# A change to a kernel

A Trainium2 kernel in Tile. Each change is traced through the code before it is run; then its result is given, and at the end why.

## The inputs

From the reference program:

~~~python
D_MODEL = 2048
BATCH = 1
SEQ = 512
DEPTH = 1
HEAD_DIM = 64
RWKV_WIDTH = 3 * D_MODEL // 8
POOL_WIDTH = D_MODEL // 4
SB_WIDTH = D_MODEL - RWKV_WIDTH - POOL_WIDTH
D_MIX = RWKV_WIDTH + POOL_WIDTH + SB_WIDTH
RWKV_HEADS = RWKV_WIDTH // HEAD_DIM
SB_HEADS = SB_WIDTH // HEAD_DIM
DECAY_RANK = 64
ICLR_RANK = 64
POOL_WINDOWS = (2, 4, 8, 16)
POOL_GROUPS = len(POOL_WINDOWS)
POOL_GROUP_WIDTH = POOL_WIDTH // POOL_GROUPS
SB_BLOCK = 128
RMS_EPS = 1e-6
GN_EPS = 64e-5
A_COLS = 4 * RWKV_WIDTH + DECAY_RANK + ICLR_RANK
B_COLS = 2 * POOL_WIDTH
C_COLS = 4 * SB_WIDTH
IN_COLS = A_COLS + B_COLS + C_COLS
kernel_name = "hymba_rwkv7_pool_stickbreak"
_first_inputs = setup_inputs
_narrow_inputs = setup_inputs
~~~

The reference program's inputs, by name, type and shape:

~~~text
x: float32 [1, 512, 2048]
norm_g: float32 [1, 2048]
w_in: float32 [1, 2048, 7296]
mu_a: float32 [1, 3200]
w_up: float32 [1, 64, 768]
w0: float32 [1, 768]
a_up: float32 [1, 64, 768]
a0: float32 [1, 768]
k_k: float32 [1, 768]
k_a: float32 [1, 768]
r_k: float32 [1, 12, 64]
gn_g: float32 [1, 768]
gn_b: float32 [1, 768]
pool_w: float32 [1, 4, 128, 128]
pool_scale: float32 [1, 512]
qn_g: float32 [1, 64]
kn_g: float32 [1, 64]
w_out: float32 [1, 2048, 2048]
~~~

## The kernel

This version passes the check below. Parts that the changes do not touch are left out, as marked.

~~~python
import math
from contextlib import ExitStack, contextmanager
import concourse.bass as bass
import concourse.tile as tile
from concourse import mybir
from concourse._compat import with_exitstack
F32 = mybir.dt.float32
F32R = mybir.dt.float32r
AF = mybir.ActivationFunctionType
ALU = mybir.AluOpType
P = 128
D = 2048
T = 512
HD = 64
C = 64
NC_ = T // C
KT = D // P
NPAIR = 6
NPOOL = 4
WINDOWS = (2, 4, 8, 16)
RMS_EPS = 1e-6
GN_EPS = 64e-5
V_G = 0
V_MU = 16
V_W0 = 41
V_A0 = 47
V_KK = 53
V_KA = 59
V_RK = 65
V_GNG = 71
V_GNB = 77
V_PS = 83
V_QN = 87
V_KN = 88
NV = 89
K_ID = 0
K_ONE = 128
K_STRICT = 256
K_INCL = 320
K_ICNT = 384
K_UNIT = 448
NK = 449
NFIRST = 3
BANKS = {"pj": 2, "g": 3, "c": 2, "y": 1}
MARGIN = 2.5
TIGHT = 0.5
AHEAD = 300
EVACUATE = 25
DL = 4.0
SCAN = 150
TP = 15
def tile_order():
    tiles = [("wdad", 0)]
    for p in range(NPAIR):
        tiles += [("k", p), ("r", p)] if p == 0 else []
        tiles += [("cq", p), ("ck", p), ("cv", p), ("cg", p)]
        tiles += [("k", p + 1), ("r", p + 1)] if p + 1 < NPAIR else []
        tiles += [("v", p), ("ga", p)]
    for g in range(NPOOL):
        tiles += [("pu", g), ("pg", g)]
    return tiles
def tile_column(kind, i):
    rw, dec, pool = 768, 64, 512
    a_cols = 4 * rw + 2 * dec
    base = {
        "r": 0, "k": rw, "v": 2 * rw, "ga": 3 * rw, "wdad": 4 * rw,
        "pu": a_cols, "pg": a_cols + pool,
        "cq": a_cols + 2 * pool, "ck": a_cols + 2 * pool + rw,
        "cv": a_cols + 2 * pool + 2 * rw, "cg": a_cols + 2 * pool + 3 * rw,
    }[kind]
    return base + i * P
TILES = tile_order()
TILE_INDEX = {t: n for n, t in enumerate(TILES)}
MU_TILES = [t for t in TILES if t[0] in ("wdad", "k", "r", "v", "ga")]
MU_INDEX = {t: n for n, t in enumerate(MU_TILES)}
Y_TILE = {("a", i): i for i in range(6)} | {("b", i): 6 + i for i in range(4)} | {("c", i): 10 + i for i in range(6)}
Y_ORDER = [0, 1, 2, 3, 4, 10, 11, 12, 13, 14, 6, 7, 8, 9, 5, 15]
class Pace:
    def __init__(self):
        self.now = 0.0
        self.ready = {}
        self.read = {}
        self.busy = {"dve": [], "act": [], "pool": []}
        self.slots = {}
        self.queue = 0.0
        self.urgent = False
    @staticmethod
    def key(a):
        return a.tensor.name if hasattr(a, "tensor") else a.name
    @staticmethod
    def free(a):
        n = 1
        for e in a.shape[1:]:
            n *= e
        return n
    def place(self, eng, at, cost):
        q = self.busy[eng]
        i, t = 0, at
        for i, (b, e) in enumerate(q):
            if e <= t:
# ... lines 101 to 123 left out
    def record(self, eng, f, out, ins):
        at = self.now
        for a in ins:
            at = max(at, self.ready.get(self.key(a), 0.0))
        if self.urgent:
            end = at + 0.9 + self.cost(eng, f, out, ins)
        else:
            end = self.place(eng, at, self.cost(eng, f, out, ins))
        self.ready[self.key(out)] = end + 0.12
        for a in ins:
            k = self.key(a)
            self.read[k] = max(self.read.get(k, 0.0), end)
    def matmul(self, out, lhsT, rhs):
        n = self.free(rhs)
        m = self.free(lhsT)
        if rhs.dtype == F32R:
            c = max(n / 2400.0 + 0.010, 0.19 * m / 128)
        else:
            c = max(4 * max(n, 64) / 2400.0, 0.214 if m > 64 else 0.1) * (0.6 if m <= 64 or rhs.shape[0] <= 64 else 1.0)
        self.now += c + 0.004
        self.ready[self.key(out)] = self.now + 0.28
    def transfer(self, out, src):
        at = max(self.now, self.ready.get(self.key(src), 0.0))
        if at < self.now + 1.0:
            at = self.queue = max(at, self.queue) + 0.45
        self.ready[self.key(out)] = at + DL
    def bank(self, tag, bufs, nm):
        q = self.slots.setdefault(tag, [])
        if len(q) >= bufs:
            q.remove(min(q, key=lambda k: self.read.get(k, 1e9)))
        q.append(nm)
    def bank_at(self, tag, bufs):
        q = self.slots.get(tag, [])
        if len(q) < bufs:
            return 0.0
        return min(self.read.get(k, 1e9) for k in q)
class Timed:
    def __init__(self, engine, eng, pace):
        self.engine, self.eng, self.pace = engine, eng, pace
    def __getattr__(self, f):
        call = getattr(self.engine, f)
        if f == "preload_act_table_set":
            return call
        def issue(*args, **kw):
            aps = [a for a in list(args) + list(kw.values()) if hasattr(a, "shape")]
            out = kw["out"] if "out" in kw else args[0]
            ins = [a for a in aps if a is not out]
            if f != "memset":
                self.pace.record(self.eng, f, out, ins)
            return call(*args, **kw)
        return issue
@with_exitstack
def hybrid_trunk_kernel(ctx: ExitStack, tc: tile.TileContext, x, xT, w_in, w_out, vecs, consts, up_w, pool_w, out):
# ... lines 177 to 180 left out
    def dma(out, in_, queue=nc.sync):
        pace.transfer(out, in_)
        queue.dma_start(out=out, in_=in_)
    cp = ctx.enter_context(tc.tile_pool(name="cp", bufs=1))
    hp = ctx.enter_context(tc.tile_pool(name="hp", bufs=1))
    wp = ctx.enter_context(tc.tile_pool(name="wp", bufs=2))
    yp = ctx.enter_context(tc.tile_pool(name="yp", bufs=1))
    rp = ctx.enter_context(tc.tile_pool(name="rp", bufs=1))
    ap = ctx.enter_context(tc.tile_pool(name="ap", bufs=1))
    tp = ctx.enter_context(tc.tile_pool(name="tp", bufs=TP))
    dr = ctx.enter_context(tc.tile_pool(name="dr", bufs=2, space=bass.MemoryType.DRAM))
    ps = ctx.enter_context(tc.tile_pool(name="ps", bufs=1, space=bass.MemoryType.PSUM))
    uid = [0]
    def name(s):
        uid[0] += 1
        return f"{s}_{uid[0]}"
    TW = T + 16
    def tmpr(s="tr"):
        return tp.tile([P, TW], F32R, tag="t", name=name(s))[:, 0:T]
    def tmp(s="t", cols=T):
        return tp.tile([P, TW], F32, tag="t", name=name(s))[:, 0:cols]
    def bank(tag, s):
        t = ps.tile([P, 512], F32, tag=tag, bufs=BANKS[tag], name=name(s))
        pace.bank(tag, BANKS[tag], Pace.key(t))
        return t
    def pj():
        return bank("pj", "pj")
    def gb(s="g"):
        return bank("g", s)
    def cb(s="c"):
        return bank("c", s)
    vec = cp.tile([P, NV], F32, name="vec")
    dma(out=vec, in_=vecs)
    kon = cp.tile([P, NK], F32, name="kon")
    ident = kon[:, K_ID:K_ID + P]
    bone = kon[:, K_ONE:K_ONE + P]
    strict = kon[:, K_STRICT:K_STRICT + C]
    incl = kon[:, K_INCL:K_INCL + C]
    unit = kon[:, K_UNIT:K_UNIT + 1]
    ones_c = cp.tile([P, P], F32, name="ones_c")
    dve.memset(ones_c, 1.0)
    bone_r = cp.tile([P, P], F32R, name="bone_r")
    bmean_r = cp.tile([P, P], F32R, name="bmean_r")
    fresh = cp.tile([P, T], F32, name="fresh")
    pool.memset(fresh, 1.0)
    pool.memset(fresh[:, 0:T:C], 0.0)
    biases = cp.tile([P, 4], F32, name="biases")
    for i, b in enumerate((RMS_EPS, GN_EPS, -0.5, 0.0)):
        dve.memset(biases[:, i:i + 1], b)
    eps_rms, eps_gn, neg_half = biases[:, 0:1], biases[:, 1:2], biases[:, 2:3]
    nvec = cp.tile([P, 20], F32, name="nvec")
    def load_constants():
        dma(out=kon, in_=consts)
        dve.tensor_copy(out=bone_r, in_=bone)
        dve.tensor_scalar(bmean_r, bone, 1.0 / HD, None, ALU.mult)
        dve.tensor_scalar(nvec[:, 0:12], vec[:, V_W0:V_W0 + 12], -1.0, None, ALU.mult)
        dve.tensor_scalar(nvec[:, 13:19], vec[:, V_KA:V_KA + 6], -1.0, 1.0, ALU.mult, ALU.add)
        dve.tensor_scalar(nvec[:, 12:13], vec[:, V_QN:V_QN + 1], HD ** -0.5, None, ALU.mult)
    amr_flats = [rp.tile([P, NC_ * 4 * C], F32, tag=f"amr{i}", name=f"amr{i}") for i in range(2)]
    amrs = [a.rearrange("p (c a t) -> p c a t", c=NC_, a=4) for a in amr_flats]
    lt_flats = [rp.tile([P, NC_ * 2 * C], F32, tag=f"lt{i}", name=f"lt{i}") for i in range(2)]
    lts = [a.rearrange("p (c h t) -> p c h t", c=NC_, h=2) for a in lt_flats]
    hh = [hp.tile([P, T], F32R, tag=f"hh{k}", name=f"hh{k}") for k in range(KT)]
    hl = [hp.tile([P, T], F32R, tag=f"hl{k}", name=f"hl{k}") for k in range(KT)]
    rstd = cp.tile([P, T], F32, name="rstd")
    xsum = cp.tile([P, 2, 4], F32, name="xsum")
    warm = ps.tile([P, 512], F32, tag="pj", bufs=BANKS["pj"], name="warm")
    for _ in range(11):
        pe.matmul(warm[:, 0:P], ones_c, ones_c, start=True, stop=True)
    xk = []
    raw0 = {}
    KQ = 4
    for pl, tag, parts in ((ap, "q2", 1), (ap, "k2", 1), (ap, "w30", 1), (rp, "bk", 2), (rp, "bkt", 2), (rp, "rx", 2),
                           (rp, "uv", 2), (None, "amr", 3), (ap, "w20", 1), (ap, "w21", 1)):
        if pl is None:
            xt = amr_flats[1][:, 0:parts * T].rearrange("p (k t) -> p k t", k=parts)
        else:
            xt = pl.tile([P, parts, T], F32, tag=tag, bufs=2 if tag in ("bk", "rx") else 1, name=name("x"))
        k = len(xk)
        dma(out=xt, in_=xT[k:k + parts].rearrange("k p t -> p k t"))
        xk += [xt[:, i, :] for i in range(parts)]
        for n in range(NFIRST if len(xk) > 2 else 1):
            j = n if len(xk) > 2 else len(xk) - 1
            kq = 0 if len(xk) < 4 else (len(xk) - 1) // KQ
            if (kq, j) not in raw0:
                raw0[kq, j] = tmp("fr")
                dma(out=raw0[kq, j], in_=w_in[j, :, kq * KQ * P:(kq + 1) * KQ * P])
    def load_h(k):
        g = vec[:, V_G + k:V_G + k + 1]
        act.activation(hh[k], xk[k], AF.Copy, scale=g)
        dve.scalar_tensor_tensor(hl[k], xk[k], g, hh[k].bitcast(F32), ALU.mult, ALU.subtract)
    def row_sums():
        for i in range(8):
            xs = lt_flats[i % 2]
            dma(out=xs, in_=x[(i // 2) * P:(i // 2 + 1) * P, (i % 2) * (D // 2):(i % 2 + 1) * (D // 2)])
            act.activation(xs, xs, AF.Square, accum_out=xsum[:, i % 2, i // 2:i // 2 + 1])
    def newton_rsqrt(ms, eps, bias, t=None):
        y0 = tmp("y0")
        act.activation(y0, ms, AF.Ln, bias=bias)
        act.activation(y0, y0, AF.Exp, scale=-0.5)
        t = tmp("nt") if t is None else t
        act.activation(t, y0, AF.Square)
        dve.scalar_tensor_tensor(t, ms, eps, t, ALU.add, ALU.mult)
        act.activation(t, t, AF.Copy, scale=-0.5, bias=1.5)
        return y0, t
    def emit_rstd():
        rt = cp.tile([P, 3, 4], F32, name="rt")
        ms, y0, t = rt[:, 0, :], rt[:, 1, :], rt[:, 2, :]
        dve.tensor_tensor(ms, xsum[:, 0, :], xsum[:, 1, :], ALU.add)
        dve.tensor_scalar(ms, ms, 1.0 / D, RMS_EPS, ALU.mult, ALU.add)
        act.activation(y0, ms, AF.Ln)
        act.activation(y0, y0, AF.Exp, scale=-0.5)
        dve.tensor_tensor(t, y0, y0, ALU.mult)
        dve.tensor_tensor(t, ms, t, ALU.mult)
        dve.tensor_scalar(t, t, -0.5, 1.5, ALU.mult, ALU.add)
        dve.tensor_tensor(y0, y0, t, ALU.mult)
        dg = tmp("dg")
        for i in range(4):
            dve.tensor_scalar(dg[:, i * P:(i + 1) * P], ident, y0[:, i:i + 1], None, ALU.mult)
        rb = gb("rb")
        pe.matmul(rb, ones_c, dg, start=True, stop=True)
        dve.tensor_copy(out=rstd, in_=rb)
    tasks = []
    def mm(o, lhsT, rhs, start=True, stop=True):
        pe.matmul(o, lhsT, rhs, start=start, stop=stop)
        pace.matmul(o, lhsT, rhs)
    def transpose(o, src):
        pe.transpose(o, src, ident)
        pace.now += 0.11
        pace.ready[Pace.key(o)] = pace.now + 0.28
    def need(*tiles, tag=None, margin=MARGIN):
        def at():
            t = max([pace.ready.get(Pace.key(a), 0.0) for a in tiles] + [0.0])
            return margin + (max(t, pace.bank_at(tag, BANKS[tag])) if tag else t)
        return at
    def need2(*tiles):
        def at():
            q = pace.slots.get("g", [])
            t = max([pace.ready.get(Pace.key(a), 0.0) for a in tiles] + [0.0])
            free = sorted([pace.read.get(k, 1e9) for k in q] + [0.0] * (BANKS["g"] - len(q)))
            return MARGIN + max(t, free[1])
        return at
    @contextmanager
    def urgent():
        with tc.high_priority(offset=SCAN):
            pace.urgent = True
            yield
            pace.urgent = False
    def soon(*tiles):
        return need(*tiles, margin=-1.5)
    def spawn(gen):
        tasks.append([gen, lambda: 0.0])
    def pump(force=False):
        for t in list(tasks):
            while t in tasks and (force or t[1]() <= pace.now):
                try:
                    t[1] = next(t[0])
                except StopIteration:
                    tasks.remove(t)
                    break
                if t[1] is None:
                    t[1] = lambda: 0.0
                    break
    got = {}
    def split(src):
        h = tmpr("sh")[:, 0:src.shape[-1]]
        l = tmpr("sl")[:, 0:src.shape[-1]]
        act.copy(out=h, in_=src)
        dve.tensor_tensor(l, src, h.bitcast(F32), ALU.subtract)
        return h, l
    def block_sum(o, blocks, parts):
        mm(o, blocks, parts[0], True, False)
        mm(o, blocks, parts[1], False, True)
    HK = KT // 2
    def split_weights(src):
        raw = wp.tile([P, HK * P], F32, tag="raw", bufs=2, name=name("raw"))
        dma(out=raw, in_=src)
        wh = wp.tile([P, HK * P], F32R, tag="wh", name=name("wh"))
        wl = wp.tile([P, HK * P], F32R, tag="wl", name=name("wl"))
        act.copy(out=wh, in_=raw)
        dve.tensor_tensor(wl, raw, wh.bitcast(F32), ALU.subtract)
        return wh, wl
    def three(out_ps, ah, al, bh, bl, first, last):
        mm(out_ps, ah, bh, first, False)
        pump()
        mm(out_ps, ah, bl, False, False)
        pump()
        mm(out_ps, al, bh, False, last)
        pump()
    stream = []
    for n in range(NFIRST, len(TILES)):
        for half in range(2):
# ... lines 373 to 378 left out
    def fetch(i):
        if i < len(stream) and i not in fetched:
            with tc.high_priority(offset=AHEAD if i > 1 else 60):
                fetched[i] = split_weights(stream[i])
    def weights(i):
        fetch(i)
        fetch(i + 1)
        return fetched.pop(i)
    def project(n):
        o = pj()
        for half in range(2):
            wh, wl = weights(2 * (n - NFIRST) + half)
            for j in range(HK):
                k = half * HK + j
                sl = slice(j * P, (j + 1) * P)
                three(o, wh[:, sl], wl[:, sl], hh[k], hl[k], k == 0, k == KT - 1)
        return o
    def scaled(o):
        u = tmp("u")
        with tc.high_priority(offset=EVACUATE):
            dve.tensor_tensor(u, o, rstd, ALU.mult)
        return u
    def shifted(o, n, dst=None):
        mu = vec[:, V_MU + MU_INDEX[TILES[n]]:V_MU + MU_INDEX[TILES[n]] + 1]
        u = tmp("u", T + 1)
        pool.memset(u[:, 0:1], 0.0)
        with tc.high_priority(offset=EVACUATE):
            dve.tensor_tensor(u[:, 1:], o, rstd, ALU.mult)
        d = tmp("d")
        pool.tensor_tensor(d, u[:, :T], u[:, 1:], ALU.subtract)
        s = dst if dst is not None else d
        dve.scalar_tensor_tensor(s, d, mu, u[:, 1:], ALU.mult, ALU.add)
        return s
    def sigmoid(src, bias=None, post=None):
        e = tmp("e")
        if bias is None:
            act.activation(e, src, AF.Exp, scale=-1.0)
        else:
            act.activation(e, src, AF.Exp, scale=-1.0, bias=bias)
        pool.tensor_scalar(e, e, 1e18, None, ALU.min)
        act.activation(e, e, AF.Ln, bias=1.0)
        if post is None:
            act.activation(e, e, AF.Exp, scale=-1.0)
        else:
            act.activation(e, e, AF.Exp, scale=-1.0, bias=post)
        return e
    yt = {}
    yd = {}
    def ytile(branch, i):
        n = Y_TILE[(branch, i)]
        yt[n] = yp.tile([P, T], F32, tag=f"y{branch}{i % 2}", name=f"y{n}")
        return yt[n]
    def put_away(branch, i):
        n = Y_TILE[(branch, i)]
        if n not in Y_ORDER[-2:]:
            yd[n] = dr.tile([P, T], F32, tag=f"y{n}", bufs=1, name=f"yd{n}")
            dma(out=yd[n], in_=yt.pop(n))
    def scratch(tag, s):
        return yp.tile([P, T], F32, tag=tag, name=name(s))
    def silu_into(dst, src):
        s = sigmoid(src)
        pool.tensor_tensor(dst, src, s, ALU.mult)
    wd2 = cp.tile([P, T], F32R, name="wd2")
    ad2 = cp.tile([P, T], F32R, name="ad2")
    lo, hi = slice(0, HD), slice(HD, P)
    quad = ((0, lo, hi), (1, hi, lo))
    B = 32
    def rwkv(p):
        col = lambda v: vec[:, v + p:v + p + 1]
        amr_flat, amr, lt = amr_flats[p % 2], amrs[p % 2], lts[p % 2]
        while ("k", p) not in got or (p > 0 and not done.get(("mid", p - 1))):
            yield None
        ks = got.pop(("k", p))
        up = tmp("up", 2 * P)
        dma(out=up, in_=up_w[p])
        uph, upl = split(up)
        sq = tmp("sq")
        act.activation(sq, ks, AF.Square, scale=col(V_KK))
        sqp = split(sq)
        yield need(uph, upl, wd2, tag="g")
        dec = gb("dec")
        mm(dec, uph[:, 0:P], wd2, True, False)
        mm(dec, upl[:, 0:P], wd2, False, True)
        lam = sigmoid(dec, bias=nvec[:, p:p + 1], post=neg_half)
        yield need(ad2, tag="g")
        av = gb("av")
        mm(av, uph[:, P:2 * P], ad2, True, False)
        mm(av, upl[:, P:2 * P], ad2, False, True)
        a = sigmoid(av, bias=nvec[:, 6 + p:7 + p])
        yield need(*sqp, tag="g")
        ss = gb("ss")
        block_sum(ss, bone_r, sqp)
        rn = sq
# ... lines 472 to 475 left out
        c = tmp("c")
        dve.tensor_tensor_scan(c, fresh, lam, 0.0, ALU.mult, ALU.add)
        e = tmp("E", NC_ * (C + 1)).rearrange("p (c t) -> p c t", c=NC_)
        pool.memset(e[:, :, 0:1], 1.0)
        c3 = c.rearrange("p (c t) -> p c t", t=C)
        act.activation(e[:, :, 1:], c3, AF.Exp, scale=-1.0)
# ... lines 482 to 484 left out
        ec = rp.tile([P, NC_], F32, tag="ec", bufs=2, name=name("ec"))
        pool.tensor_copy(out=ec, in_=e[:, :, C])
        yield soon(rn)
        kkn = rn
# ... lines 489 to 491 left out
        dve.tensor_tensor(ba, kkn, a, ALU.mult)
        ba3 = ba.rearrange("p (c t) -> p c t", t=C)
        kp = a
        act.activation(a, a, AF.Identity, scale=col(V_KA), bias=nvec[:, 13 + p:14 + p])
        dve.tensor_tensor(kp, a, ks, ALU.mult)
        kp3 = kp.rearrange("p (c t) -> p c t", t=C)
        while p > 1 and not done.get(("rwkv", p - 2)):
            yield None
        bk = rp.tile([P, NC_, 2, C], F32, tag="bk", bufs=2, name=name("bk"))
        for h, s, other in quad:
            dve.scalar_tensor_tensor(bk[s, :, h, :], ba3[s], -1.0, ei3[s], ALU.mult, ALU.mult)
            dve.tensor_tensor(bk[s, :, 1 - h, :], kp3[s], ei3[s], ALU.mult)
            dve.tensor_tensor(amr[s, :, h, :], kk3[s], e[s, :, 0:C], ALU.mult)
        while ("r", p) not in got:
            yield None
        rs = got.pop(("r", p))
        r3 = rs.rearrange("p (c t) -> p c t", t=C)
        dve.tensor_tensor(amr[lo, :, 2, :], r3[lo], e[lo, :, 1:], ALU.mult)
        pool.tensor_tensor(amr[hi, :, 3, :], r3[hi], e[hi, :, 1:], ALU.mult)
        m1 = tmp("m1")
        bv = scratch(f"bv{p % 2}", "bv")
        dve.scalar_tensor_tensor(m1, rs, col(V_RK), kp, ALU.mult, ALU.mult)
        yield soon(rs)
        rx = rp.tile([P, NC_, 2, C], F32, tag="rx", bufs=2, name=name("rx"))
        ms = strict.rearrange("p (o t) -> p o t", o=1)
        mi = incl.rearrange("p (o t) -> p o t", o=1)
        for half in range(2):
            cs = slice(4 * half, 4 * half + 4)
            yield need2(*([amr_flat, bk] if half == 0 else []))
            gs = [gb("gm"), gb("gm")]
            for j in range(4):
                cc = 4 * half + j
                for h, s, other in quad:
                    mm(gs[h][:, j * P:(j + 1) * P], bk[s, cc, :, :], amr[s, cc, h:4:2, :])
            for h, s, other in quad:
                g4 = gs[h].rearrange("p (c a t) -> p c a t", c=4, a=2)
                dve.tensor_tensor(lt[s, cs, h, :], g4[s, :, 0, :], ms[s].to_broadcast([HD, 4, C]), ALU.mult)
                dve.tensor_tensor(amr[other, cs, h, :], g4[other, :, 0, :], ms[other].to_broadcast([HD, 4, C]), ALU.mult)
                dve.tensor_tensor(rx[:, cs, h, :], g4[:, :, 1, :], mi.to_broadcast([P, 4, C]), ALU.mult)
        s1 = dr.tile([32, B, B], F32, tag="s1", name=name("s1"))
        s2 = dr.tile([32, B, B], F32, tag="s2", name=name("s2"))
        s1v = s1.rearrange("(c h b) s t -> s c h b t", h=2, b=2)
        s2v = s2.rearrange("(c h b) s t -> s c h b t", h=2, b=2)
        for h in range(2):
            for b in range(2):
                r0 = h * HD + b * B
                dma(out=s1v[:, :, h, b, :], in_=lt[r0:r0 + B, :, h, b * B:(b + 1) * B])
        m1p = split(m1)
        yield need(*m1p, tag="g")
        bn = gb("bn")
        block_sum(bn, bone_r, m1p)
        act.copy(out=bv, in_=bn)
        nblk = rp.tile([P, B, B], F32, tag="bk", bufs=2, name=name("nblk"))
        xblk = tmp("xblk", 8 * B).rearrange("p (i t) -> p i t", t=B)
        s1r = s1.rearrange("k (i g) t -> g k i t", g=4)
        s2r = s2.rearrange("k (i g) t -> g k i t", g=4)
        for r in range(4):
            dma(out=nblk[r * B:(r + 1) * B], in_=s1)
        dma(out=xblk, in_=s1r)
        yield soon(xblk)
        pr = tmp("pr")
        for j in range(1, B - 1):
            m = B - 1 - j
            ni = (j + 3) // 4
            prv = pr[:, :ni * m].rearrange("p (s t) -> p s t", t=m)
            dve.tensor_tensor(prv, xblk[:, 0:ni, j:j + 1].to_broadcast([P, ni, m]),
                              nblk[:, j:j + 1, j + 1:B].to_broadcast([P, ni, m]), ALU.mult)
            dve.tensor_tensor(xblk[:, 0:ni, j + 1:B], xblk[:, 0:ni, j + 1:B], prv, ALU.add)
            if j % 6 == 0:
                yield soon(xblk)
        for r in range(4):
            dve.memset(xblk.rearrange("p i t -> p (i t)")[r * B:(r + 1) * B, r:8 * B:B + 4], 1.0)
        dma(out=s2r, in_=xblk)
        for h in range(2):
            for b in range(2):
                r0 = h * HD + b * B
                dma(out=lt[r0:r0 + B, :, h, b * B:(b + 1) * B], in_=s2v[:, :, h, b, :])
        yield soon(lt)
        xt = tmp("xt", NC_ * B)
        xt3 = xt.rearrange("p (c t) -> p c t", t=B)
        for h in range(2):
            dve.transpose(xt3[h * HD:h * HD + B], lt[h * HD:h * HD + B, :, h, 0:B])
        yield need(xt, tag="g")
        q1 = gb("q1")
        w1 = tmp("w1", NC_ * B)
        for cc in range(NC_):
            for h in range(2):
                r0 = h * HD
                mm(q1[r0 + B:r0 + 2 * B, cc * B:(cc + 1) * B], lt[r0:r0 + B, cc, h, B:C], xt3[r0:r0 + B, cc, :])
        for h in range(2):
            r0 = h * HD + B
            dve.tensor_copy(out=w1[r0:r0 + B, :], in_=q1[r0:r0 + B, :NC_ * B])
        yield need(w1, tag="g")
        q2 = gb("q2")
        for cc in range(NC_):
            for h in range(2):
                r0 = h * HD
                mm(q2[r0:r0 + B, cc * B:(cc + 1) * B], w1[r0 + B:r0 + C, cc * B:(cc + 1) * B], lt[r0 + B:r0 + C, cc, h, B:C])
        for h in range(2):
            r0 = h * HD
            dve.tensor_copy(out=lt[r0:r0 + B, :, h, B:C], in_=q2[r0:r0 + B, :NC_ * B].rearrange("p (c t) -> p c t", t=B))
        done[("mid", p)] = True
        while p > 0 and not done.get(("rwkv", p - 1)):
            yield None
        bkt = rp.tile([P, NC_, P], F32, tag="bkt", name=name("bkt"))
        for half in range(2):
            yield need(bk, tag="g")
            tr = gb("tr")
            for j in range(4):
                transpose(tr[:, j * P:(j + 1) * P], bk[:, 4 * half + j, :, :])
            act.copy(out=bkt[:, 4 * half:4 * half + 4, :], in_=tr.rearrange("p (c t) -> p c t", c=4))
        while ("v", p) not in got:
            yield None
        vs = got.pop(("v", p))
        dve.tensor_tensor(bv, bv, vs, ALU.mult)
        uv = rp.tile([P, NC_, 2, C], F32, tag="uv", name=name("uv"))
        yield need(vs, tag="g")
        vt = gb("vt")
        for j in range(4):
            transpose(vt[:, j * P:(j + 1) * P], vs[:, j * P:(j + 1) * P])
        vt4 = vt.rearrange("p (c h v) -> p c h v", c=4, h=2)
        for h, dst in ((0, hi), (1, lo)):
            for par, src in ((0, lo), (1, hi)):
                act.copy(out=uv[dst, par::2, h, :], in_=vt4[src, :, h, :])
        y = scratch("yc", "yc")
        for h, s, o in quad:
            pool.memset(uv[s, 0, h, :], 0.0)
        for cc in range(NC_):
            last = cc + 1 == NC_
            yield need(amr_flat, uv, tag="c", margin=TIGHT)
            wus = cb("wus")
            wps, ups, sps = wus[:, 0:P], wus[:, P:P + C], wus[:, 2 * P:3 * P]
            mm(wps, amr[:, cc, 0:2, :], uv[:, cc, :, :])
            wsb = rp.tile([P, C], F32, tag="wsb", bufs=2, name=name("wsb"))
            with urgent():
                dve.tensor_copy(out=wsb[lo, :], in_=wps[lo, 0:C])
                dve.tensor_copy(out=wsb[hi, :], in_=wps[hi, C:P])
                if not last:
                    se = rp.tile([P, C], F32, tag="se", bufs=2, name=name("se"))
                    for h, s, o in quad:
                        pool.tensor_scalar(se[s, :], uv[s, cc, h, :], ec[s, cc:cc + 1], None, ALU.mult)
            yield need(wsb, lt, tag="y" if cc % 4 == 0 else None, margin=TIGHT)
            mm(ups, lt[:, cc, :, :], wsb)
            if cc % 4 == 0:
                ybank = bank("y", "y")
            yps = ybank[:, (cc % 4) * P:(cc % 4 + 1) * P]
            mm(yps, uv[:, cc, :, :], amr[:, cc, 2:4, :], True, False)
            with urgent():
                dve.tensor_copy(out=uv[lo, cc, 0, :], in_=ups[lo, :])
                dve.tensor_copy(out=uv[hi, cc, 1, :], in_=ups[hi, :])
            yield need(uv, margin=TIGHT + 0.1)
            if not last:
                mm(sps, bkt[:, cc, :], uv[:, cc, :, :])
                with urgent():
                    for h, s, o in quad:
                        dve.scalar_tensor_tensor(uv[s, cc + 1, h, :], sps[s, h * C:(h + 1) * C], ec[s, cc:cc + 1], se[s, :], ALU.mult, ALU.add)
            mm(yps, uv[:, cc, :, :], rx[:, cc, :, :], False, True)
            if cc % 4 == 3:
                y4 = ybank.rearrange("p (c h t) -> p c h t", c=4, h=2)
                yo = y[:, (cc - 3) * C:(cc + 1) * C].rearrange("p (c t) -> p c t", t=C)
                for h, s, o in quad:
                    act.copy(out=yo[s], in_=y4[s, :, h, :])
        done[("rwkv", p)] = True
        yp2 = split(y)
        yield need(*yp2, tag="g")
        mu = gb("mu")
        block_sum(mu, bmean_r, yp2)
        dve.tensor_tensor(y, y, mu, ALU.subtract)
        sq = tmp("sq")
        act.activation(sq, y, AF.Square)
        sqp = split(sq)
        yield need(*sqp, tag="g")
        var = gb("var")
        block_sum(var, bmean_r, sqp)
        act.activation(sq, var, AF.Ln, bias=eps_gn)
        act.activation(sq, sq, AF.Exp, scale=-0.5)
        dve.scalar_tensor_tensor(y, y, col(V_GNG), sq, ALU.mult, ALU.mult)
        dve.scalar_tensor_tensor(y, y, col(V_GNB), bv, ALU.add, ALU.add)
        gate = yt[Y_TILE[("a", p)]]
        dve.tensor_tensor(gate, y, gate, ALU.mult)
        put_away("a", p)
        done[("gn", p)] = True
    def attention(p):
        qk = []
        for kind, gain, slot in (("cq", nvec[:, 12:13], "aq"), ("ck", vec[:, V_KN:V_KN + 1], "ak")):
            while (kind, p) not in got:
                yield None
            raw = got.pop((kind, p))
            dst = scratch(slot, kind)
            sq = tmp("qs")
            act.activation(sq, raw, AF.Square)
            sqp = split(sq)
            yield need(*sqp, tag="g")
            ms = gb("qm")
            block_sum(ms, bmean_r, sqp)
            y0, t = newton_rsqrt(ms, RMS_EPS, eps_rms, sq)
# ... lines 688 to 690 left out
        q, k = qk
        yield need(q, k)
        kr = tmpr("kr")
        act.copy(out=kr, in_=k)
        klo = tmpr("klo")
        dve.tensor_tensor(klo, k, kr.bitcast(F32), ALU.subtract)
        head = []
        for h in range(2):
            s = slice(h * HD, (h + 1) * HD)
            other = hi if h == 0 else lo
            q2 = ap.tile([P, T], F32R, tag="q2", name=name("q2"))
            k2 = ap.tile([P, T], F32R, tag="k2", name=name("k2"))
# ... lines 703 to 706 left out
            kl2 = ap.tile([P, T], F32R, tag="kl2", name=name("kl2"))
# ... lines 708 to 710 left out
            for segs, width in ((((3, 0),), 512), (((2, 0), (0, 384)), 512), (((1, 0),), 256)):
# ... lines 712 to 720 left out
                w = ap.tile([P, width], F32, tag=f"w{segs[0][0]}{h}", name=name("w"))
                act.copy(out=w, in_=z[:, 0:width])
                pool.affine_select(out=diag(w), in_=diag(w), pattern=pat, compare_op=ALU.is_gt, fill=-1e5, base=0, channel_multiplier=1)
                n = ap.tile([P, 512], F32, tag="n", bufs=2, name=name("n"))[:, 0:width]
                m = ap.tile([P, 512], F32, tag="m", bufs=1, name=name("m"))[:, 0:width]
# ... lines 726 to 739 left out
            if h == 0:
# ... lines 741 to 744 left out
                vt = ap.tile([P, 4, P], F32, tag="vt", name=name("vt"))
# ... lines 746 to 750 left out
        for js, width in (((0,), 512), ((1, 3), 512), ((2,), 256)):
            parts = []
            for h in range(2):
# ... lines 754 to 763 left out
                wt = ap.tile([P, T], F32, tag=home, name=name("wt"))[:, 0:width] if home else tmp("wt", width)
# ... lines 765 to 778 left out
    def pooling(g):
# ... lines 780 to 786 left out
        span = 1
        while span < win:
            nxt = tmp("psum", 16 + T)
            pool.memset(nxt[:, 0:16], 0.0)
            dve.tensor_tensor(nxt[:, 16:], cur[:, 16:], cur[:, 16 - span:16 + T - span], ALU.add)
            cur = nxt
            span *= 2
        d = tmp("pd")
        dve.scalar_tensor_tensor(d, cur[:, 16:], 1.0 / win, u[:, 16:], ALU.mult, ALU.subtract)
        edge = tp.tile([P, 16], F32, tag="edge", bufs=1, name=name("edge"))
        dve.tensor_tensor(edge[:, 0:win], cur[:, 16:16 + win], kon[:, K_ICNT + g * 16:K_ICNT + g * 16 + win], ALU.mult)
        dve.tensor_tensor(d[:, 0:win], edge[:, 0:win], u[:, 16:16 + win], ALU.subtract)
        while ("pg", g) not in got:
            yield None
        yield need(d, pw, tag="g")
        o = gb("po")
        mm(o, pw, d)
        y = yt[Y_TILE[("b", g)]] = got.pop(("pg", g))
        dve.scalar_tensor_tensor(y, o, vec[:, V_PS + g:V_PS + g + 1], y, ALU.mult, ALU.mult)
        put_away("b", g)
        done[("pool", g)] = True
    done = {}
    act.preload_act_table_set("natural_log_exp_and_others")
    def finish(n, o):
        kind, i = TILES[n]
        if kind == "wdad":
            wa = shifted(o, n)
            th = act.activation(wa[lo, :], wa[lo, :], AF.Tanh)
            with tc.issue_after(th.ins):
                act.preload_act_table_set("natural_log_exp_and_others")
            act.copy(out=wd2[lo, :], in_=wa[lo, :])
            dve.tensor_tensor(wd2[hi, :], wa[lo, :], wd2[lo, :].bitcast(F32), ALU.subtract)
            act.copy(out=ad2[hi, :], in_=wa[hi, :])
            dve.tensor_tensor(ad2[lo, :], wa[hi, :], ad2[hi, :].bitcast(F32), ALU.subtract)
        elif kind in ("k", "r", "v"):
            got[(kind, i)] = shifted(o, n)
        elif kind == "ga":
            silu_into(ytile("a", i), shifted(o, n))
        elif kind in ("cq", "ck", "cv"):
            got[(kind, i)] = scaled(o)
        elif kind == "cg":
            silu_into(ytile("c", i), scaled(o))
            got[(kind, i)] = True
        elif kind == "pu":
            u = tmp("pu", 16 + T)
            pool.memset(u[:, 0:16], 0.0)
            dve.tensor_tensor(u[:, 16:], o, rstd, ALU.mult)
            got[(kind, i)] = u
        else:
            u = scaled(o)
            silu_into(u, u)
            got[(kind, i)] = u
    spare = [rp.tile([P, 2, T], F32R, tag=t, bufs=2, name=name("first")) for t in ("bk", "rx")]
    def first_home(i):
        if i < 4:
            return spare[i // 2][:, i % 2, :]
        return yp.tile([P, T], F32R, tag=("ya0", "ya1", "yc0", "yc1", "aq", "ak", "bv0", "bv1")[i - 4], name=name("first"))
    first = [bank(("c", "c", "y")[n], "first") for n in range(NFIRST)]
    for kq in range(KT // KQ):
        parts = []
        for j in range(KQ):
            load_h(kq * KQ + j)
            if j < NFIRST:
                raw = raw0[kq, j]
                fh, fl = (first_home(6 * (kq % 2) + 2 * j + i) for i in range(2))
                act.copy(out=fh, in_=raw)
                dve.tensor_tensor(fl, raw, fh.bitcast(F32), ALU.subtract)
                parts.append((fh, fl))
        for j in range(KQ):
            k = kq * KQ + j
            for n in range(NFIRST):
                sl = slice(j * P, (j + 1) * P)
                three(first[n], parts[n][0][:, sl], parts[n][1][:, sl], hh[k], hl[k], k == 0, k == KT - 1)
    load_constants()
    with tc.high_priority(offset=100):
        row_sums()
    for h, s, other in quad:
        for i in range(2):
            pool.memset(amrs[i][other, :, 2 + h, :], 0.0)
            pool.memset(lts[i][s, :, 1 - h, :], 0.0)
    def begin():
        yield need(xsum, tag="g")
        emit_rstd()
        for n in range(NFIRST):
            finish(n, first[n])
    spawn(begin())
    for p in range(NPAIR):
        spawn(rwkv(p))
        spawn(attention(p))
    for g in range(NPOOL):
        spawn(pooling(g))
    ready = {n: ({"a": "gn", "b": "pool", "c": "att"}[br], i) for (br, i), n in Y_TILE.items()}
    yin = {}
    def load_y(i):
        if i < KT and i not in yin:
            n = Y_ORDER[i]
            while not done.get(ready[n]):
                pump(True)
            if n in yd:
                yin[i] = tmp("yin")
                dma(out=yin[i], in_=yd[n])
            else:
                yin[i] = yt[n]
    for n in range(NFIRST, len(TILES)):
# ... lines 891 to 895 left out
    def split_y(i):
        for a in range(i, min(i + 5, KT - 2) if i < KT - 2 else KT):
            load_y(a)
        k = Y_ORDER[i]
        yh[k] = hp.tile([P, T], F32R, tag=f"hh{i}", name=f"yh{k}")
        yl[k] = hp.tile([P, T], F32R, tag=f"hl{i}", name=f"yl{k}")
        with tc.high_priority(offset=SCAN if i < 8 else 0):
            act.copy(out=yh[k], in_=yin[i])
            dve.tensor_tensor(yl[k], yin[i], yh[k].bitcast(F32), ALU.subtract)
    tags = ("pj", "pj", "g", "g", "g", "c", "c", "y")
    used = 0
    for nb in range(4):
# ... lines 908 to 911 left out
        for i2 in range(KT // 2):
# ... lines 913 to 916 left out
            for tb in range(4):
                ts_ = slice(tb * P, (tb + 1) * P)
                for i in (2 * i2, 2 * i2 + 1):
                    k = Y_ORDER[i]
                    sl = slice((i % 2) * 512, (i % 2) * 512 + 512)
                    three(accs[tb], yh[k][:, ts_], yl[k][:, ts_], wh[:, sl], wl[:, sl], i == 0, i == KT - 1)
        for tb in range(4):
# ... lines 924 to 927 left out
def _pack(inputs):
# ... lines 929 to 940 left out
    vecs = np.zeros((P, NV), x.dtype)
    def put(at, v):
        v = np.asarray(v).reshape(-1, P)
        vecs[:, at:at + v.shape[0]] = v.T
# ... lines 945 to 956 left out
    put(V_QN, np.tile(f["qn_g"][0], 2))
    put(V_KN, np.tile(f["kn_g"][0], 2))
# ... lines 959 to 968 left out
    ups = np.stack([np.tile(f[n][0], (2, 1)).reshape(P, NPAIR, P) for n in ("w_up", "a_up")], axis=2)
# ... lines 970 to 974 left out
def kernel(**inputs):
# ... lines 976 to 981 left out
    for n, a in arrays.items():
        args[n] = nc.dram_tensor(f"in_{n}", a.shape, mybir.dt.from_np(a.dtype), kind="ExternalInput").ap()
    out = nc.dram_tensor("out_0", (T, D), F32, kind="ExternalOutput").ap()
# ... lines 985 to 989 left out
~~~

## The check

Each version is built for the chip and then run in the instruction-level simulator with its race detector on. The run must end, and the outputs must be finite and agree with the reference within bounds. A version can fail by a data race, a semaphore race, a deadlock, NaN or inf, wrong values, a read of memory that it has not written, or a refusal by the build. The simulator fills memory that was never written with NaN and refuses most reads of bytes that still belong to an earlier tile. Tile gives a tile its slot at its first write; tiles of one tag take their slots in the order in which the code first writes them, while other ready work may be reordered; a deadlock over slots is found when the kernel is built.

## Change 1, to the kernel above

~~~diff
--- before.py
+++ after.py
@@ -43,12 +43,12 @@
 NFIRST = 3
 BANKS = {"pj": 2, "g": 3, "c": 2, "y": 1}
 MARGIN = 2.5
-TIGHT = 0.5
+TIGHT = 0.8
 AHEAD = 300
 EVACUATE = 25
 DL = 4.0
 SCAN = 150
-TP = 15
+TP = 16
 def tile_order():
     tiles = [("wdad", 0)]
     for p in range(NPAIR):
@@ -236,8 +236,8 @@
         dve.tensor_scalar(nvec[:, 0:12], vec[:, V_W0:V_W0 + 12], -1.0, None, ALU.mult)
         dve.tensor_scalar(nvec[:, 13:19], vec[:, V_KA:V_KA + 6], -1.0, 1.0, ALU.mult, ALU.add)
         dve.tensor_scalar(nvec[:, 12:13], vec[:, V_QN:V_QN + 1], HD ** -0.5, None, ALU.mult)
-    amr_flats = [rp.tile([P, NC_ * 4 * C], F32, tag=f"amr{i}", name=f"amr{i}") for i in range(2)]
-    amrs = [a.rearrange("p (c a t) -> p c a t", c=NC_, a=4) for a in amr_flats]
+    amr_flat = rp.tile([P, NC_ * 4 * C], F32, tag="amr", name="amr")
+    amr = amr_flat.rearrange("p (c a t) -> p c a t", c=NC_, a=4)
     lt_flats = [rp.tile([P, NC_ * 2 * C], F32, tag=f"lt{i}", name=f"lt{i}") for i in range(2)]
     lts = [a.rearrange("p (c h t) -> p c h t", c=NC_, h=2) for a in lt_flats]
     hh = [hp.tile([P, T], F32R, tag=f"hh{k}", name=f"hh{k}") for k in range(KT)]
@@ -250,12 +250,12 @@
     xk = []
     raw0 = {}
     KQ = 4
-    for pl, tag, parts in ((ap, "q2", 1), (ap, "k2", 1), (ap, "w30", 1), (rp, "bk", 2), (rp, "bkt", 2), (rp, "rx", 2),
+    for pl, tag, parts in ((ap, "q2", 1), (ap, "k2", 1), (ap, "w30", 1), (rp, "bk", 2), (rp, "bx", 4),
                            (rp, "uv", 2), (None, "amr", 3), (ap, "w20", 1), (ap, "w21", 1)):
         if pl is None:
-            xt = amr_flats[1][:, 0:parts * T].rearrange("p (k t) -> p k t", k=parts)
+            xt = amr_flat[:, 0:parts * T].rearrange("p (k t) -> p k t", k=parts)
         else:
-            xt = pl.tile([P, parts, T], F32, tag=tag, bufs=2 if tag in ("bk", "rx") else 1, name=name("x"))
+            xt = pl.tile([P, parts, T], F32, tag=tag, bufs=2 if tag in ("bk", "bx") else 1, name=name("x"))
         k = len(xk)
         dma(out=xt, in_=xT[k:k + parts].rearrange("k p t -> p k t"))
         xk += [xt[:, i, :] for i in range(parts)]
@@ -445,8 +445,8 @@
     B = 32
     def rwkv(p):
         col = lambda v: vec[:, v + p:v + p + 1]
-        amr_flat, amr, lt = amr_flats[p % 2], amrs[p % 2], lts[p % 2]
-        while ("k", p) not in got or (p > 0 and not done.get(("mid", p - 1))):
+        lt = lts[p % 2]
+        while ("k", p) not in got or (p > 0 and not done.get(("inv", p - 1))):
             yield None
         ks = got.pop(("k", p))
         up = tmp("up", 2 * P)
@@ -495,7 +495,7 @@
         act.activation(a, a, AF.Identity, scale=col(V_KA), bias=nvec[:, 13 + p:14 + p])
         dve.tensor_tensor(kp, a, ks, ALU.mult)
         kp3 = kp.rearrange("p (c t) -> p c t", t=C)
-        while p > 1 and not done.get(("rwkv", p - 2)):
+        while (p > 0 and not done.get(("mid", p - 1))) or (p > 1 and not done.get(("rwkv", p - 2))):
             yield None
         bk = rp.tile([P, NC_, 2, C], F32, tag="bk", bufs=2, name=name("bk"))
         for h, s, other in quad:
@@ -506,13 +506,12 @@
             yield None
         rs = got.pop(("r", p))
         r3 = rs.rearrange("p (c t) -> p c t", t=C)
-        dve.tensor_tensor(amr[lo, :, 2, :], r3[lo], e[lo, :, 1:], ALU.mult)
-        pool.tensor_tensor(amr[hi, :, 3, :], r3[hi], e[hi, :, 1:], ALU.mult)
+        dve.tensor_tensor(amr[:, :, 3, :], r3, e[:, :, 1:], ALU.mult)
         m1 = tmp("m1")
         bv = scratch(f"bv{p % 2}", "bv")
         dve.scalar_tensor_tensor(m1, rs, col(V_RK), kp, ALU.mult, ALU.mult)
         yield soon(rs)
-        rx = rp.tile([P, NC_, 2, C], F32, tag="rx", bufs=2, name=name("rx"))
+        bx = rp.tile([P, NC_, 2, 2, C], F32, tag="bx", bufs=2, name=name("bx"))
         ms = strict.rearrange("p (o t) -> p o t", o=1)
         mi = incl.rearrange("p (o t) -> p o t", o=1)
         for half in range(2):
@@ -522,12 +521,12 @@
             for j in range(4):
                 cc = 4 * half + j
                 for h, s, other in quad:
-                    mm(gs[h][:, j * P:(j + 1) * P], bk[s, cc, :, :], amr[s, cc, h:4:2, :])
+                    mm(gs[h][:, j * P:(j + 1) * P], bk[s, cc, :, :], amr[s, cc, h:4:3 - h, :])
             for h, s, other in quad:
                 g4 = gs[h].rearrange("p (c a t) -> p c a t", c=4, a=2)
                 dve.tensor_tensor(lt[s, cs, h, :], g4[s, :, 0, :], ms[s].to_broadcast([HD, 4, C]), ALU.mult)
                 dve.tensor_tensor(amr[other, cs, h, :], g4[other, :, 0, :], ms[other].to_broadcast([HD, 4, C]), ALU.mult)
-                dve.tensor_tensor(rx[:, cs, h, :], g4[:, :, 1, :], mi.to_broadcast([P, 4, C]), ALU.mult)
+                dve.tensor_tensor(bx[:, cs, 1, h, :], g4[:, :, 1, :], mi.to_broadcast([P, 4, C]), ALU.mult)
         s1 = dr.tile([32, B, B], F32, tag="s1", name=name("s1"))
         s2 = dr.tile([32, B, B], F32, tag="s2", name=name("s2"))
         s1v = s1.rearrange("(c h b) s t -> s c h b t", h=2, b=2)
@@ -536,6 +535,12 @@
             for b in range(2):
                 r0 = h * HD + b * B
                 dma(out=s1v[:, :, h, b, :], in_=lt[r0:r0 + B, :, h, b * B:(b + 1) * B])
+        for half in range(2):
+            yield need(bk, tag="g")
+            tr = gb("tr")
+            for j in range(4):
+                transpose(tr[:, j * P:(j + 1) * P], bk[:, 4 * half + j, :, :])
+            act.copy(out=bx[:, 4 * half:4 * half + 4, 0, :, :], in_=tr.rearrange("p (c h t) -> p c h t", c=4, h=2))
         m1p = split(m1)
         yield need(*m1p, tag="g")
         bn = gb("bn")
@@ -548,6 +553,13 @@
         for r in range(4):
             dma(out=nblk[r * B:(r + 1) * B], in_=s1)
         dma(out=xblk, in_=s1r)
+        amt = rp.tile([P, NC_, P], F32, tag="bk", bufs=2, name=name("amt"))
+        for half in range(2):
+            yield need(amr_flat, tag="g")
+            tr = gb("at")
+            for j in range(4):
+                transpose(tr[:, j * P:(j + 1) * P], amr[:, 4 * half + j, 0:2, :])
+            act.copy(out=amt[:, 4 * half:4 * half + 4, :], in_=tr.rearrange("p (c t) -> p c t", c=4))
         yield soon(xblk)
         pr = tmp("pr")
         for j in range(1, B - 1):
@@ -567,6 +579,7 @@
                 r0 = h * HD + b * B
                 dma(out=lt[r0:r0 + B, :, h, b * B:(b + 1) * B], in_=s2v[:, :, h, b, :])
         yield soon(lt)
+        done[("inv", p)] = True
         xt = tmp("xt", NC_ * B)
         xt3 = xt.rearrange("p (c t) -> p c t", t=B)
         for h in range(2):
@@ -590,16 +603,29 @@
         for h in range(2):
             r0 = h * HD
             dve.tensor_copy(out=lt[r0:r0 + B, :, h, B:C], in_=q2[r0:r0 + B, :NC_ * B].rearrange("p (c t) -> p c t", t=B))
+        amx = rp.tile([P, NC_, P], F32, tag="bk", bufs=2, name=name("amx"))
+        for half in range(2):
+            yield need(lt, amt, tag="g")
+            g = gb("am")
+            for j in range(4):
+                cc = 4 * half + j
+                mm(g[:, j * P:(j + 1) * P], lt[:, cc, :, :], amt[:, cc, :])
+            act.copy(out=amx[:, 4 * half:4 * half + 4, :], in_=g.rearrange("p (c t) -> p c t", c=4))
+        for half in range(2):
+            cs = slice(4 * half, 4 * half + 4)
+            yield need2(amx, bx)
+            gs = [gb("gh"), gb("gh")]
+            for j in range(4):
+                cc = 4 * half + j
+                for h, s, other in quad:
+                    mm(gs[h][:, j * P:(j + 1) * P], amx[s, cc, :], bx[s, cc, :, h, :])
+            for h, s, other in quad:
+                g4 = gs[h].rearrange("p (c a t) -> p c a t", c=4, a=2)
+                dve.tensor_tensor(bx[other, cs, :, h, :], g4[other], bx[other, cs, :, h, :], ALU.add)
+                dve.tensor_tensor(bx[s, cs, :, h, :], g4[s], amr[s, cs, 2:4, :], ALU.add)
         done[("mid", p)] = True
         while p > 0 and not done.get(("rwkv", p - 1)):
             yield None
-        bkt = rp.tile([P, NC_, P], F32, tag="bkt", name=name("bkt"))
-        for half in range(2):
-            yield need(bk, tag="g")
-            tr = gb("tr")
-            for j in range(4):
-                transpose(tr[:, j * P:(j + 1) * P], bk[:, 4 * half + j, :, :])
-            act.copy(out=bkt[:, 4 * half:4 * half + 4, :], in_=tr.rearrange("p (c t) -> p c t", c=4))
         while ("v", p) not in got:
             yield None
         vs = got.pop(("v", p))
@@ -618,34 +644,16 @@
             pool.memset(uv[s, 0, h, :], 0.0)
         for cc in range(NC_):
             last = cc + 1 == NC_
-            yield need(amr_flat, uv, tag="c", margin=TIGHT)
-            wus = cb("wus")
-            wps, ups, sps = wus[:, 0:P], wus[:, P:P + C], wus[:, 2 * P:3 * P]
-            mm(wps, amr[:, cc, 0:2, :], uv[:, cc, :, :])
-            wsb = rp.tile([P, C], F32, tag="wsb", bufs=2, name=name("wsb"))
-            with urgent():
-                dve.tensor_copy(out=wsb[lo, :], in_=wps[lo, 0:C])
-                dve.tensor_copy(out=wsb[hi, :], in_=wps[hi, C:P])
-                if not last:
-                    se = rp.tile([P, C], F32, tag="se", bufs=2, name=name("se"))
+            yield need(bx, uv, tag="y" if cc % 4 == 0 else None if last else "c", margin=TIGHT)
+            if not last:
+                sps = cb("s")
+                mm(sps[:, 0:P], bx[:, cc, 0, :, :], uv[:, cc, :, :])
+                with urgent():
                     for h, s, o in quad:
-                        pool.tensor_scalar(se[s, :], uv[s, cc, h, :], ec[s, cc:cc + 1], None, ALU.mult)
-            yield need(wsb, lt, tag="y" if cc % 4 == 0 else None, margin=TIGHT)
-            mm(ups, lt[:, cc, :, :], wsb)
+                        dve.tensor_scalar(uv[s, cc + 1, h, :], sps[s, h * C:(h + 1) * C], ec[s, cc:cc + 1], None, ALU.mult)
             if cc % 4 == 0:
                 ybank = bank("y", "y")
-            yps = ybank[:, (cc % 4) * P:(cc % 4 + 1) * P]
-            mm(yps, uv[:, cc, :, :], amr[:, cc, 2:4, :], True, False)
-            with urgent():
-                dve.tensor_copy(out=uv[lo, cc, 0, :], in_=ups[lo, :])
-                dve.tensor_copy(out=uv[hi, cc, 1, :], in_=ups[hi, :])
-            yield need(uv, margin=TIGHT + 0.1)
-            if not last:
-                mm(sps, bkt[:, cc, :], uv[:, cc, :, :])
-                with urgent():
-                    for h, s, o in quad:
-                        dve.scalar_tensor_tensor(uv[s, cc + 1, h, :], sps[s, h * C:(h + 1) * C], ec[s, cc:cc + 1], se[s, :], ALU.mult, ALU.add)
-            mm(yps, uv[:, cc, :, :], rx[:, cc, :, :], False, True)
+            mm(ybank[:, (cc % 4) * P:(cc % 4 + 1) * P], uv[:, cc, :, :], bx[:, cc, 1, :, :])
             if cc % 4 == 3:
                 y4 = ybank.rearrange("p (c h t) -> p c h t", c=4, h=2)
                 yo = y[:, (cc - 3) * C:(cc + 1) * C].rearrange("p (c t) -> p c t", t=C)
@@ -836,7 +844,7 @@
             u = scaled(o)
             silu_into(u, u)
             got[(kind, i)] = u
-    spare = [rp.tile([P, 2, T], F32R, tag=t, bufs=2, name=name("first")) for t in ("bk", "rx")]
+    spare = [rp.tile([P, 2, T], F32R, tag=t, bufs=2, name=name("first")) for t in ("bk",)] + [rp.tile([P, 4, T], F32R, tag="bx", bufs=2, name=name("first"))]
     def first_home(i):
         if i < 4:
             return spare[i // 2][:, i % 2, :]
@@ -862,8 +870,9 @@
         row_sums()
     for h, s, other in quad:
         for i in range(2):
-            pool.memset(amrs[i][other, :, 2 + h, :], 0.0)
             pool.memset(lts[i][s, :, 1 - h, :], 0.0)
+        one = ident[s, h * C:(h + 1) * C].rearrange("p (o t) -> p o t", o=1)
+        pool.tensor_copy(out=amr[s, :, 2, :], in_=one.to_broadcast([C, NC_, C]))
     def begin():
         yield need(xsum, tag="g")
         emit_rstd()
~~~

### Trace

1. Diff in order:
- `TIGHT` 0.5 to 0.8 affects only emission timing. `TP` 15 to 16 adds one slot to tag "t".
- `amr_flats[0..1]` become one `amr_flat` (8 KiB), which is also the home of three x parts.
- x loads: tags "bkt" (2) and "rx" (2) are replaced by "bx" (4 parts, bufs 2).
- rwkv's start gate moves from `("mid", p-1)` to `("inv", p-1)`. The mid gate moves to just before `bk`.
- amr plane 3 becomes r*e on all partitions, and plane 2 becomes an identity written once.
- `rx` becomes `bx` [P,8,2,2,64]; the Gram rhs becomes `h:4:3 - h`.
- `bk` transposes move earlier, into `bx` plane 0. New `amt` and `amx` use tag "bk".
- A new product adds into `bx`. The scan loses `wsb`, `se` and the ups step.
- The spare tiles and the initial memsets change.

2. x loading. Parts run 1,1,1,2,4,2,3,1,1, a sum of 16 = KT. `len(xk)` takes 1,2,3,5,9,11,14,15,16. The raw0 keys are: len 1 gives (0,0), len 2 gives (0,1), len 3 adds (0,2), 5 gives kq 1, 9 gives kq 2, 14 gives kq 3. All 12 keys that the first loop reads exist. They occupy 12 of 16 "t" slots.

3. Spare tiles. "bk" holds an x tile and a spare, two slots; "bx" likewise. `first_home(i)` for i<4 uses `spare[i // 2][:, i % 2, :]`, so the [P,4,T] tile is used only in its first two planes, and each plane is written before its matmul reads. Space: `amr1` (8 KiB), bkt (4), rx (8), wsb and se (about 1) leave; bx (16) and one t slot (about 2) arrive. The total falls.

4. Is every byte of amr written after its use for x? Plane 2: `pool.tensor_copy(out=amr[s, :, 2, :], in_=one.to_broadcast(...))` runs for lo with ident columns 0:64 and for hi with columns 64:128, a true 64x64 identity in each half. `load_constants()` is emitted earlier, so ident is loaded. Plane 3 comes from `amr[:, :, 3, :]`, all 128 partitions. Planes 0 and 1 come from `amr[s, :, h, :]` and `amr[other, cs, h, :]`, which together fill both halves. GpSimd sees SBUF only. Closed.

5. Gram slice: h=0 gives `0:4:3` = planes 0,3; h=1 gives `1:4:2` = planes 1,3. Each is A and r, with contraction over s only. So r on all partitions does no harm: only partitions s are read for head h.

6. One amr for all heads: may pair p+1 overwrite what p still reads? Readers for p are the Gram matmuls, the `amt` transposes and `amr[s, cs, 2:4, :]` in the additions, all emitted before `done[("mid", p)]`. Pair p+1 writes amr only after `not done.get(("mid", p - 1))` lets it go. Tile orders the rest by access. The scan no longer reads amr.

7. Tag "bk", two slots, order bk, nblk, amt, amx. bk(0) and nblk(0) fill both. `amt` needs bk(0) free: its readers, Gram and transposes, are emitted earlier. `amx` needs a slot while amt is live: nblk's readers, the loop to j = 30, are earlier in the code and precede lt, which amx reads. bk(1) comes after mid(0) and takes amt's slot; nblk(1) takes amx's, read by emitted matmuls. The same cycle holds at p=5. No ring of waits here.

8. bx, two slots: bx(p+1) is written after mid(p) and after `done.get(("rwkv", p - 2))` in p+1's terms, so bx(p-1) is finished. Two live at most.

9. Algebra. With X=[S;V] in uv, the old code formed U = L^T A^T X, then used bk and rx on U and V. Now `amt` = A^T (rows h,t), and `lt[:, cc, :, :]` as stationary gives L^T A^T = (AL)^T in `amx`. Zero off-head blocks of lt are still set by `lts[i][s, :, 1 - h, :]`. Then `amx[s, cc, :]` [64,128] with `bx[s, cc, :, h, :]` [64,2,64] gives AL times the b rows. Rows `other` (V) add to the existing k rows; rows s (S) become g plus the identity for the state and plus r for the output.

10. State: `sps` has rows (h,channel). Its diagonal block times ec is ec(S + K^T V + B^T U), equal to the old sps*ec + se. Output: one matmul replaces S r plus the rx product. uv rows s are no longer overwritten by U, which is what X requires. `uv[s, 0, h, :]` is memset, V covers chunks through `par::2`, and S for cc=1..7 is written at cc=0..6. At cc=7 no state is needed.

11. In-place hazard in bx: both heads' matmuls of a half read `bx[s, cc, :, h, :]` before that half's DVE writes are emitted; head 0 and head 1 use different h planes and each half uses different cc. Each DVE add has one PSUM and one SBUF input on equal partitions. Closed by tracked dependencies.

12. PSUM. `gs` uses two of three g banks, guarded by `need2`. In the y bank each chunk is one start-and-stop matmul on its own 128 columns. The Trainium skill's PSUM page says that a first_mm clears the bits of the bank and not its data, so earlier columns survive. The copy at cc=3 precedes the second ybank at cc=4. Tag c holds one bank per step, read straight away.

13. Precision: could I + g lose the identity? The inverse decay can make plane 0 large, but ec scales the same channel down afterwards, so lost bits of the identity are weighted by small ec. The old order met the same large factors in bkt times U. No finding.

14. Tag "t" with the earlier start: pair p+1 may hold its e, inverse e, kkn, ba and kp while pair p still needs `xt` and `w1`, whose results lead to mid(p), which p+1 awaits. Could the slots run out? One slot is added against two more overlapping tiles. Parts of attention and of the cost model that fix the emission order are left out, so the peak cannot be counted. `xt` and `w1` release after reads that need no further t tile. This stays a possible build deadlock, not a shown one.

15. `ec`, two slots: ec(p+1) may be emitted before ec(p-1)'s later readers. Those readers do not depend on ec(p+1), so the wait can end.

16. Weighing: reads, shapes, slots of "bk" and "bx", and the algebra all close. The residual doubt is slot pressure on "t". The riskiest new access is the single amr rewritten by p+1, closed by the mid gate before `bk`. The forecast is a pass, with a build-time slot deadlock as the main alternative.

Verdict before the run: it passes the check (chance of passing: 75 in 100).

### Result

The version passed the check.

## Why change 1 passed

A near version deadlocked:

~~~text
DeadlockException: Deadlock detected!
Tile y2_3416 (needed by I-3428, InstTensorTensor from kernel.py::173) is waiting for a slot of tag 'ya0' of pool 'yp' (bufs=1); all of that tag's slots are held by y0_1384.
Tile y3_4173 (needed by I-4185, InstTensorTensor from kernel.py::173) is waiting for a slot of tag 'ya1' of pool 'yp' (bufs=1); all of that tag's slots are held by y1_2478.
[cut]
~~~

From that version to this one:

~~~diff
--- before.py
+++ after.py
@@ -645,5 +645,5 @@
         for cc in range(NC_):
             last = cc + 1 == NC_
-            yield need(bx, uv, tag="c" if not last else "y", margin=TIGHT)
+            yield need(bx, uv, tag="y" if cc % 4 == 0 else None if last else "c", margin=TIGHT)
             if not last:
                 sps = cb("s")
~~~

The riskiest spot is the pacing wait in front of each scan chunk. `bank_at` takes `self.read.get(k, 1e9)`, so a bank that no emitted instruction has read counts as due at 1e9. Tag "y" has one bank, and the chunks from cc=4 on share the ybank opened at cc=4. Its first read is the copy under `if cc % 4 == 3`, after the cc=7 wait. The near version asked for `tag="c" if not last else "y"`, so at cc=7 the task waited for a read that only it could emit. Only a forced pump, such as `pump(True)` in `load_y`, would resume it.

`put_away("a", 0)` comes after the scan, so the write of y2 in `silu_into(ytile("a", i), ...)` was emitted while y0 held 'ya0'. The message names that pair. Pair 1 waits on `done.get(("rwkv", p - 1))`, which likely explains y3 behind y1. The rest of the cycle is cut from the message.

The passing line asks for "y" only at cc=0 and cc=4, where a new bank is opened and the previous holder's reads are already emitted. At cc=7 it asks for None. The rule comes from the code; the deadlock comes from the message.

On a chip. No chip run of this version is shown, and a pass in the simulator leaves that open.

The trace in hindsight. The forecast was right. The reasons miss the place where the near version broke, though: no step tests the `tag=` argument of the scan's `yield need(bx, uv, ...)`. Step 1 mentions emission timing only for `TIGHT`, and step 12 checks the order of the y bank's copies, not the wait before cc=7. Step 9 with step 10 carried the values, steps 6 to 8 the slots of amr, "bk" and "bx". Recounted, the x parts sum to 16, raw0 has 12 keys, and 21 KiB leaves against about 18 KiB that arrives. Step 14 rested on left-out lines. The pass settles its doubt about "t" and the `ec` order of step 15 for this build, and step 13's precision for the test's inputs.

To carry over. When a change to this paced emitter moves a bank's allocation or a `need(..., tag=...)`, check at the first, middle and last chunk that the bank waited for already has a read emitted, and that the waiting task is not the one that must emit it.
